# A change to a kernel

A Trainium2 kernel in raw Bass for eight cores. Each change is traced through the code before it is run; then its result is given, and at the end why.

## The inputs

From the reference program:

~~~python
D_MODEL = 1024
BATCH = 8
SEQ = 2048
DEPTH = 1
DEC_BATCH = 128
DEC_SEQ = 1
PAST_LEN = 16384
PAGE_SIZE = 128
D_CONV = D_MODEL
CONV_WIDTH = 31
D_POOL = D_MODEL
POOL_WINDOWS = (2, 4, 8, 16)
POOL_GROUPS = len(POOL_WINDOWS)
POOL_GW = D_POOL // POOL_GROUPS
POOL_MAX = 16
D_FF = ((8 * D_MODEL // 3 + 127) // 128) * 128
N_MOD = 9
D_IN = 2 * D_CONV + D_POOL + 2 * D_MODEL
DN_ALPHA = (2.0 * DEPTH) ** 0.25
DN_BETA = (8.0 * DEPTH) ** -0.25
FFN_RES = 0.5
LN_EPS = 1e-5
kernel_name = "gated_conv_pool_macaron_decoder_step"
def setup_inputs(seed: int = 0) -> dict:
    key = jax.random.key(seed)
    ks = jax.random.split(key, 32)
    f32 = jnp.float32
    def nrm(k, shape, scale):
        return jax.random.normal(k, shape, f32) * scale
    def gain(k, shape):
        return 1.0 + 0.05 * jax.random.normal(k, shape, f32)
    L = DEPTH
    return {
        "x_prompt": nrm(ks[0], (BATCH, SEQ, D_MODEL), 1.0),
        "x_sample": nrm(ks[1], (DEC_BATCH, DEC_SEQ, D_MODEL), 1.0),
        "state_conv": nrm(ks[2], (L, DEC_BATCH, CONV_WIDTH - 1, D_CONV), 0.5),
        "state_pool": nrm(ks[3], (L, DEC_BATCH, POOL_MAX - 1, D_POOL), 1.0),
        "c_prompt": nrm(ks[4], (BATCH, D_MODEL), 1.0),
        "c_sample": nrm(ks[5], (DEC_BATCH, D_MODEL), 1.0),
        "w_ada": nrm(ks[6], (L, D_MODEL, N_MOD * D_MODEL), 0.5 * D_MODEL ** -0.5),
        "b_ada": nrm(ks[7], (L, N_MOD * D_MODEL), 0.01),
        "ffn1_w_in": nrm(ks[8], (L, D_MODEL, 2 * D_FF), D_MODEL ** -0.5),
        "ffn1_w_out": nrm(ks[9], (L, D_FF, D_MODEL), DN_BETA * D_FF ** -0.5),
        "ln1_g": gain(ks[10], (L, D_MODEL)),
        "ln1_b": nrm(ks[11], (L, D_MODEL), 0.02),
        "w_in": nrm(ks[12], (L, D_MODEL, D_IN), D_MODEL ** -0.5),
        "conv_w": nrm(ks[13], (L, CONV_WIDTH, D_CONV), CONV_WIDTH ** -0.5),
        "conv_b": nrm(ks[14], (L, D_CONV), 0.02),
        "conv_ln_g": gain(ks[15], (L, D_CONV)),
        "conv_ln_b": nrm(ks[16], (L, D_CONV), 0.02),
        "w_conv_out": nrm(ks[17], (L, D_CONV, D_MODEL), D_CONV ** -0.5),
        "pool_w": nrm(ks[18], (L, POOL_GROUPS, POOL_GW, POOL_GW), POOL_GW ** -0.5),
        "pool_scale": 1.0 + 0.1 * jax.random.normal(ks[19], (L, D_POOL), f32),
        "w_pool_out": nrm(ks[20], (L, D_POOL, D_MODEL), D_POOL ** -0.5),
        "w_out": nrm(ks[21], (L, D_MODEL, D_MODEL), DN_BETA * D_MODEL ** -0.5),
        "ln2_g": gain(ks[22], (L, D_MODEL)),
        "ln2_b": nrm(ks[23], (L, D_MODEL), 0.02),
        "ffn2_w_in": nrm(ks[24], (L, D_MODEL, 2 * D_FF), D_MODEL ** -0.5),
        "ffn2_w_out": nrm(ks[25], (L, D_FF, D_MODEL), DN_BETA * D_FF ** -0.5),
        "ln3_g": gain(ks[26], (L, D_MODEL)),
        "ln3_b": nrm(ks[27], (L, D_MODEL), 0.02),
    }
~~~

## The kernel

This version passes the check below. Parts that the changes do not touch are left out, as marked.

~~~python
import numpy as np
from contextlib import ExitStack
import concourse.bass as bass
import concourse.mybir as mybir
from concourse.bass_utils import run_bass_kernel_spmd
F32 = mybir.dt.float32
BF16 = mybir.dt.bfloat16
AF = mybir.ActivationFunctionType
ALU = mybir.AluOpType
AX = mybir.AxisListType
D = 1024
KC = 8
DFF = 2816
FC = 22
NP = 1024
SW = 16
EPS = 1e-5
ALPHA = 2.0 ** 0.25
EPS_DN = EPS / (ALPHA * ALPHA)
# ... lines 20 to 33 stand in the diff
class Grp:
    def __init__(self, name, w, nb):
        self.name = name
        self.W = w
        self.NB = nb
        self.tiles = [(c, nb) for c in range(0, w, nb)]
        self.nt = len(self.tiles)
        self.s = w > NP
# ... lines 42 to 53 left out
def rect(x):
# ... lines 55 to 59 left out
    p0, f0 = divmod(x.offset, row)
    hi = f0 + 1
    for st, n in dims[1:]:
        hi += st * (n - 1)
    return (x.tensor.name, p0, p0 + dims[0][1], f0 * es, hi * es)
class Sched:
    ENGS = ("pe", "act", "dve", "pool", "sp")
# ... lines 67 to 71 left out
    def add(self, eng, fn, reads=(), writes=(), dma_sem=None, n_dma=0):
        deps = []
        seen = set()
        op = Op(eng, fn, deps)
        def push(o):
            if id(o) not in seen:
                seen.add(id(o))
                deps.append(o)
        rr = [rect(x) for x in reads]
        ww = [rect(x) for x in writes]
        for n, p0, p1, b0, b1 in rr:
            for r in self.rec.get(n, ()):
                if r[5] and r[0] < p1 and p0 < r[1] and r[2] < b1 and b0 < r[3]:
                    push(r[4])
        for n, p0, p1, b0, b1 in ww:
            keep = []
            for r in self.rec.get(n, ()):
                if r[0] < p1 and p0 < r[1] and r[2] < b1 and b0 < r[3]:
                    push(r[4])
                    if p0 <= r[0] and r[1] <= p1 and b0 <= r[2] and r[3] <= b1:
                        continue
                keep.append(r)
            self.rec[n] = keep
        if dma_sem is not None:
            c = self.dma_counts.get(dma_sem, 0) + 16 * n_dma
            self.dma_counts[dma_sem] = c
            op.dma_sem = dma_sem
            op.dma_val = c
        for n, p0, p1, b0, b1 in rr:
            lst = self.rec.setdefault(n, [])
            if dma_sem is None:
                lst[:] = [r for r in lst if r[5] or r[4].eng != eng or r[4].dma_sem is not None
                          or (r[0], r[1], r[2], r[3]) != (p0, p1, b0, b1)]
            lst.append((p0, p1, b0, b1, op, False))
        for n, p0, p1, b0, b1 in ww:
            self.rec.setdefault(n, []).append((p0, p1, b0, b1, op, True))
        self.ops[eng].append(op)
        self.all_ops.append(op)
        return op
# ... lines 111 to 123 left out
    def emit(self, eng, handle, prog_sems, dma_sems):
        waited = {}
        for op in self.ops[eng]:
            need = {}
            for d in op.deps:
                if d.dma_sem is not None:
                    key, val, sem = ("dma", d.dma_sem), d.dma_val, dma_sems[d.dma_sem]
# ... lines 131 to 139 left out
            ins = op.fn(handle)
            if op.marked:
                ins.then_inc(prog_sems[eng], 1)
class Background:
    def __init__(self):
        self.gens = []
    def add(self, g):
        self.gens.append(g)
    def step(self, n=1):
        for _ in range(n):
            while self.gens:
# ... lines 151 to 155 left out
    def drain(self):
        while self.gens:
            self.step()
def build_program():
    nc = bass.Bass("TRN2", target_bir_lowering=False)
    S = Sched()
    bg = Background()
    def din(name, shape):
        return nc.dram_tensor(name, list(shape), F32, kind="ExternalInput").ap()
    def dout(name, shape):
        return nc.dram_tensor(name, list(shape), F32, kind="ExternalOutput").ap()
    def dscr(name, shape, dt):
        return nc.dram_tensor(name, list(shape), dt, kind="Internal").ap()
    x_d = {"a": din("x_a", [KC, 128, GA.W]), "b": din("x_b", [KC, 128, GB.W])}
    sconv = din("sconv", [SW, 30, D])
    spool = din("spool", [SW, 15, D])
    sconvT = din("sconvT", [KC, 128, SW * 30])
    spoolT = din("spoolT", [KC, 128, SW * 15])
    c_all = din("c_all", [128, KC * 17])
    w_ada = din("w_ada", [18, 128, SLOT])
    ba_d = din("b_ada", [128, 72])
    pv_d = din("pvec", [128, 80])
    ffn_in_w = [din("ffn1_w_in", [11, 128, SLOT]), din("ffn2_w_in", [11, 128, SLOT])]
    ffn_out_w = [din("ffn1_w_out", [KC, 128, FC * 128]), din("ffn2_w_out", [KC, 128, FC * 128])]
    w_in = din("w_in", [10, 128, SLOT])
    w_co = din("w_conv_out", [2, 128, SLOT])
    w_po = din("w_pool_out", [2, 128, SLOT])
# ... lines 183 to 189 stand in the diff
    invc_d = din("invc", [128, 64])
    y_d = {"a": dout("y_a", [KC, 128, NP + SW]), "b": dout("y_b", [KC, 128, NP])}
    ncp_d = dout("ncp", [128, KC * 32])
    npp_d = dout("npp", [128, KC * NQ * UH])
    gls_d = dout("gls_o", [128, KC * SW])
    ups_d = dout("ups_o", [128, KC * SW])
    ncs_d = dout("ncs", [SW, 29, D])
    nps_d = dout("nps", [SW, 14, D])
# ... lines 198 to 212 stand in the diff
        cws = sb("cws", [128, KC, 31])
# ... lines 214 to 220 stand in the diff
        VS = sb("VS", [128, NG * (GHAL + NM)], BF16)
        ring = sb("ring", [128, NSLOT, SLOT], BF16)
        scr = [sb("scr0", [128, GA.W]), sb("scr1", [128, GA.W])]
# ... lines 224 to 230 stand in the diff
        gls = sb("gls", [128, KC, SW])
        ups = sb("ups", [128, KC, SW])
        ctx = sb("ctx", [128, KC, SW])
# ... lines 234 to 256 stand in the diff
        def dma(eng, sem, pairs, reads, writes, **kw):
            SEMS.setdefault(sem, None)
            def fn(e):
                ins = None
                for (dst, src) in pairs:
                    ins = e.dma_start(out=dst, in_=src, **kw)
                    ins.then_inc(SEMS[sem], 16)
                return ins
            return S.add(eng, fn, reads=reads, writes=writes, dma_sem=sem, n_dma=len(pairs))
        def dk(name, i):
            return (name, 0, 1, i, i + 1)
        def aps(*xs):
            return [x for x in xs if not isinstance(x, (int, float))]
        def act(out, in_, func, bias=0.0, scale=1.0):
            S.add("act", lambda e: e.activation(out=out, in_=in_, func=func, bias=bias, scale=scale),
                  reads=[in_] + aps(bias, scale), writes=[out])
        def tt(out, in0, in1, op, eng="dve"):
            S.add(eng, lambda e: e.tensor_tensor(out=out, in0=in0, in1=in1, op=op), reads=[in0, in1], writes=[out])
        def stt(out, in0, scalar, in1, op0, op1):
            S.add("dve", lambda e: e.scalar_tensor_tensor(out=out, in0=in0, scalar=scalar, in1=in1, op0=op0, op1=op1),
                  reads=[in0, in1] + aps(scalar), writes=[out])
        def tsc(out, in0, s1, s2, op0, op1):
            S.add("dve", lambda e: e.tensor_scalar(out=out, in0=in0, scalar1=s1, scalar2=s2, op0=op0, op1=op1),
                  reads=[in0] + aps(s1, s2), writes=[out])
        def cpy(out, in_, eng="dve"):
            S.add(eng, lambda e: e.tensor_copy(out=out, in_=in_), reads=[in_], writes=[out])
        def mset(out, v, eng="dve"):
            S.add(eng, lambda e: e.memset(out, v), writes=[out])
        def pb(b, g):
            return ps[:, 3 * b:3 * b + g.nt, 0:g.NB]
        def pbs(b):
            return ps[:, 3 * b + 2, 328:344]
        def P3(ap, g):
            return ap.rearrange("p (t n) -> p t n", n=g.NB)
        def mm(outs, lhs, rhs, nk, order=None, mid=None):
            order = list(range(nk)) if order is None else list(order)
            for i, k in enumerate(order):
                lt, rt = lhs(k), rhs(k)
                if mid is not None and i == nk // 2:
                    mid()
                def fn(e, i=i, lt=lt, rt=rt):
                    ins = None
                    for o, c0, n in outs:
                        ins = e.matmul(o, lt, rt[:, c0:c0 + n], start=(i == 0), stop=(i == nk - 1))
                    return ins
                S.add("pe", fn, reads=[lt] + [rt[:, c0:c0 + n] for _, c0, n in outs], writes=[o for o, _, _ in outs])
# ... lines 303 to 305 left out
        def wblock(src, n=SLOT, key=()):
# ... lines 307 to 322 left out
        class Feed:
            def __init__(self, g, src, name, order, c0=0, n=None, slots=None, sem="xi"):
                n = g.W if n is None else n
                self.args = (g, src, name, order, c0, n, sem)
# ... lines 327 to 329 left out
            def load(self):
                g, src, name, order, c0, n, sem = self.args
                if self.at < len(order):
# ... lines 333 to 335 left out
                    dma("sp", sem + str(i), [(ap, src[oc][:, c0:c0 + n])], [dk(name, oc)], [ap])
# ... lines 337 to 342 left out
        def ada_block(i):
# ... lines 344 to 346 left out
            def fn(e):
                ins = None
                for m in range(4):
                    for k in range(KC):
                        ins = e.matmul(ps[:, bank, m * 17:(m + 1) * 17], v[:, k, m * 128:(m + 1) * 128], cT[:, k, :],
# ... lines 352 to 354 left out
            pieces = [(2 * i, 2, 0), (8 + 2 * i, 2, 34)] if i < 4 else [(4 * i, 4, 0)]
            for idx, n, o in pieces:
                src = ps[:, bank, o:o + n * 17].rearrange("p (m t) -> p m t", t=17)
# ... lines 358 to 360 left out
                if m in (1, 4, 7):
                    stt(dst, src, 1.0, bb, ALU.add, ALU.add)
                elif m in gate_f:
                    stt(dst, src, gate_f[m], bb, ALU.mult, ALU.add)
                else:
                    tt(dst, src, bb, ALU.add)
        def h_main(g, c, src, mb, eng):
            hh = h_t[g.name]
            if eng == "dve":
                tsc(hh[:, c, 0:NP], src[:, 0:NP], modp(mb + 1, c), modp(mb, c), ALU.mult, ALU.add)
            else:
                act(hh[:, c, 0:NP], src[:, 0:NP], AF.Identity, bias=modp(mb, c), scale=modp(mb + 1, c))
        def h_samp(g, c, src, mb):
            if g.s:
                hh = h_t[g.name]
                t = ts[:, 4 + c % 2, :]
                tt(t, src[:, NP:NP + SW], mods(mb + 1, c), ALU.mult)
                tt(hh[:, c, NP:NP + SW], t, mods(mb, c), ALU.add)
        def setup():
            dma("sp", "s_c", [(cin[:, :, :], c_all.rearrange("p (c t) -> p c t", t=17))], [], [cin[:, :, :]])
            dma("sp", "s_p", [(baT[:, :], ba_d[:, :]), (pT[:, :], pv_d[:, :])], [], [baT[:, :], pT[:, :]])
            for i in range(4):
                o = VB[:, 2 * i * GA.W:(2 * i + 2) * GA.W].rearrange("p (c n) -> p c n", c=2)
                dma("sp", "s_x%d" % i, [(o, x_d["a"][2 * i:2 * i + 2].rearrange("c p n -> p c n"))], [], [o])
            mset(ones_bf[:, :], 1.0 / D)
            mset(epsT[:, 0:1], EPS)
            mset(epsT[:, 1:2], EPS_DN)
            mset(h_t["a"][:, :, NP + SW:GA.W], 0.0)
            act(cT[:, :, :], cin[:, :, :], AF.Silu)
            for m, f in gate_f.items():
                b = baT[:, m * 8:(m + 1) * 8]
                S.add("dve", lambda e, b=b, f=f: e.tensor_scalar_mul(out=b, in0=b, scalar1=f), reads=[b], writes=[b])
            for i in range(4):
                ada_block(i)
                for c in (2 * i, 2 * i + 1):
# ... lines 396 to 415 stand in the diff
            for c in range(KC):
                h_main(GB, c, f.got[c], 0, "act")
                f.load()
                yield
        def sample_loads(src, n):
            o = VS[:, 0:2 * KC * n].bitcast(F32).rearrange("p (c n) -> p c n", n=n)
            dma("sp", "sx%d" % n, [(o, src.rearrange("c p n -> p c n"))], [], [o])
            return o
        def sample_conv_state(buf, c):
            a3 = buf[:, c, :].rearrange("p (s k) -> p s k", k=30)
            w = cws[:, c, 0:30].unsqueeze(1).to_broadcast([128, SW, 30])
            tt(a3, a3, w, ALU.mult)
            o = ctx[:, c, :]
            S.add("dve", lambda e: e.tensor_reduce(out=o, in_=a3, axis=AX.X, op=ALU.add), reads=[a3], writes=[o])
            b = pv("conv_b", c)
            S.add("dve", lambda e: e.tensor_scalar_add(out=o, in0=o, scalar1=b), reads=[o, b], writes=[o])
        def sample_pool_state(buf, c):
# ... lines 433 to 435 left out
            S.add("dve", lambda e: e.tensor_reduce(out=o, in_=a3, axis=AX.X, op=ALU.add), reads=[a3], writes=[o])
            if w > 2:
                S.add("dve", lambda e: e.tensor_scalar_mul(out=o, in0=o, scalar1=1.0 / w), reads=[o], writes=[o])
        def fold_loads():
            o = VS[:, FO:FO + SLOT].bitcast(F32)
            dma("sp", "s_pw", [(o, pool_w[:, :])], [], [o])
        def fold_scale():
            o = VS[:, FO:FO + SLOT].bitcast(F32)
            for i in range(8):
                f = 0.5 if i < 2 else 1.0
                tsc(poolw[:, i // 2, i % 2, :], o[:, i * 256:(i + 1) * 256], pv("pscale", i), f, ALU.mult, ALU.mult)
        def fold_src(half):
            o = 0 if half else FO
            return VS[:, o:o + SLOT]
        def fold_weight(half):
            dma("pool", "s_wp%d" % half, [(fold_src(half), w_po[half])], [], [fold_src(half)], max_dma_last_dim=8192)
        def fold_step(n):
# ... lines 453 to 455 left out
            gi, ic = divmod(c, 2)
            bk = ps[:, 6 + c % 2, :]
            def fn(e):
                ins = None
                for j in range(2):
                    ins = e.matmul(bk, poolw[:, gi, j, ic * 128:(ic + 1) * 128], wsrc[:, 2 * gi + j, :], start=(j == 0), stop=(j == 1))
# ... lines 462 to 484 left out
        def resid(g, pp, samp, oc, gm, x, r0=0, n=None, sums=True):
            n = g.W if n is None else n
            first, last = oc == 0, oc == KC - 1
            hh = h_t[g.name]
            v = chunk(VB, g, oc)[:, r0:r0 + n]
            nt, nb = pp.shape[1], pp.shape[2]
# ... lines 491 to 507 left out
            sq = scr[oc % 2][:, r0:r0 + n]
            act(sq, v, AF.Square)
            def later():
# ... lines 511 to 513 left out
                for i, a in ((0, v), (1, sq)):
                    acc = lnsum(g, i, r0, n)
                    src = held_first[0][i] if held_first[0] is not None else acc
# ... lines 517 to 542 left out
        def ln_stats(g, c0, n):
# ... lines 544 to 546 left out
            def st(e):
# ... lines 548 to 551 left out
        def finish_stats(p6, p7, ms, rs_):
            act(ms, p6, AF.Copy)
            act(rs_, p6, AF.Square)
            tt(rs_, p7, rs_, ALU.subtract)
# ... lines 556 to 558 left out
        def gen_ln(g, gname, bname, mod, dst, dname, tiles=None):
            tiles = g.tiles if tiles is None else tiles
# ... lines 561 to 565 left out
            ms, rs_ = mean_sb[:, r0:r0 + rn], rstd_sb[:, r0:r0 + rn]
# ... lines 567 to 571 left out
            for k in range(KC + 2):
                if mod is not None and k >= 2:
                    h_samp(g, k - 2, xs[k - 2], mod)
                if k < KC:
                    v = chunk(VB, g, k)[:, r0:r0 + rn]
                    tt(v, v, ms, ALU.subtract)
                    stt(v, v, pv(gname, k), rs_, ALU.mult, ALU.mult)
                c = k - 1
                if 0 <= c < KC:
                    v = chunk(VB, g, c)[:, r0:r0 + rn]
                    if mod is None:
                        act(v, v, AF.Identity, bias=pv(bname, c))
                        nn = min(rn, (NP + SW if g.s else NP) - r0)
                        dma("sp", "yo%d" % c, [(dst[c][:, r0:r0 + nn], v[:, 0:nn])], [v[:, 0:nn]], [dk(dname, c)])
                    else:
                        xs[c] = v
                        act(v, v, AF.Identity, bias=pv(bname, c))
                        dma("sp", "xo%d" % c, [(dst[c], v)], [v], [dk(dname, c)])
                        h_main(g, c, v, mod, "act")
                yield
        def pieces(b, g, c0, c1):
            out = []
            while c0 < c1:
                t, o = divmod(c0, g.NB)
                n = min(c1 - c0, g.NB - o)
                out.append((ps[:, 3 * b + t, o:o + n], c0, n))
                c0 += n
            return out
# ... lines 600 to 602 left out
        def mixer(g, x1name, x1src):
            first = g is GA
            hh = h_t[g.name]
            hrhs = lambda k: hh[:, k, :]
            def pooled(c):
                return pool3[:, c * g.W:(c + 1) * g.W]
            def siluln(c):
                return chunk(VS, g, c)
            def merged(c):
                return pool3[:, c * g.W:(c + 1) * g.W]
# ... lines 613 to 624 stand in the diff
                    ws[0] = wblock(w_in[2 + c // 4])
                    ws[1] = wblock(w_in[c // 4])
                o = (c % 4) * 128
                z = scr[c % 2][:, 0:g.W]
                for b in (0, 1):
                    v = sl(ws[b], KC, 512)
                    mm(bank(b, g), lambda k, v=v, o=o: v[:, k, o:o + 128], hrhs, KC)
                    if b == 0:
                        act(P3(z, g), pb(0, g), AF.Sigmoid)
                        if c > 0:
                            bg.step(1)
                st = glst[:, c % 2, :]
                if g.s:
                    n1 = 2 * g.NB
                    tt(st[:, 0:n1].rearrange("p (t n) -> p t n", n=g.NB), ps[:, 3:5, 0:g.NB], z[:, 0:n1].rearrange("p (t n) -> p t n", n=g.NB), ALU.mult)
                    tt(st[:, n1:NP], ps[:, 5, 0:NP - n1], z[:, n1:NP], ALU.mult)
# ... lines 641 to 678 stand in the diff
            gb_w = [wblock(w_in[8]), wblock(wp_dr[0], key=[wpk(0)])]
            if first:
                for b in range(2):
                    mset(UPQ[:, 3 * b, :, 0:UH], 0.0)
            for i, c in enumerate(UORD):
                gi = c // 2
                w = POOL_W[gi]
                us = ublk[c // 4]
                v = sl(us, KC, 512)
                o = (c % 4) * 128
                b = i % 2
                mm(bank(b, g), lambda k, v=v, o=o: v[:, k, o:o + 128], hrhs, KC)
                U, P, Q = UPQ[:, 3 * b], UPQ[:, 3 * b + 1], UPQ[:, 3 * b + 2]
# ... lines 692 to 700 stand in the diff
                act(uhalo[:, c, :, :], U[:, :, NM:UR], AF.Copy)
# ... lines 702 to 737 stand in the diff
                v = sl(s, KC, 512)
                cc = oc % 4
                mm(bank(0, g), lambda k: v[:, k, cc * 128:(cc + 1) * 128], hrhs, KC)
# ... lines 741 to 773 stand in the diff
                stt(csb[:, :, :], gls[:, :, :], 1.0, cws[:, :, 30:31].to_broadcast([128, KC, SW]), ALU.mult, ALU.mult)
                tt(csb[:, :, :], csb[:, :, :], ctx[:, :, :], ALU.add)
                cpy(sbf[:, :, 0, :], csb[:, :, :])
                tt(sbf[:, :, 1, :], csb[:, :, :], csb[:, :, :], ALU.mult)
                so = ps[:, 7, 0:32]
                def fn(e):
                    ins = None
                    for c in range(KC):
                        ins = e.matmul(so, ones_bf[:, :], sbf[:, c].rearrange("p a n -> p (a n)"), start=(c == 0), stop=(c == KC - 1))
                    return ins
                S.add("pe", fn, reads=[sbf[:, :, :, :], ones_bf[:, :]], writes=[so])
                t0, t1 = ts[:, 0, :], ts[:, 1, :]
                cpy(t0, so[:, 0:16])
                tt(t1, t0, t0, ALU.mult)
                tt(t1, so[:, 16:32], t1, ALU.subtract)
                rstd_of(t1, 0)
                yield
                b3 = lambda t: t.unsqueeze(1).to_broadcast([128, KC, SW])
                p3 = lambda nm: pT[:, PV[nm] * 8:PV[nm] * 8 + 8].unsqueeze(2).to_broadcast([128, KC, SW])
                cs = csb[:, :, :]
                tt(cs, cs, b3(t0), ALU.subtract)
                tt(cs, cs, b3(t1), ALU.mult)
                tt(cs, cs, p3("cln_g"), ALU.mult)
                tt(cs, cs, p3("cln_b"), ALU.add)
                so2 = VS[:, 0:KC * g.W].rearrange("p (c n) -> p c n", n=g.W)[:, :, NP:NP + SW]
                act(so2, cs, AF.Silu)
# ... lines 800 to 802 left out
            def gated(w_g0, wy, rhs_fn, order, gate_b, w0=None):
                for half in range(2):
                    s_g, s_y = w0 if w0 and half == 0 else (wblock(w_in[w_g0 + half]), wy(half))
                    vy = sl(s_y, KC, 512)
                    for cc in range(4):
                        oc = half * 4 + cc
# ... lines 809 to 834 left out
        def tail(g, f, gm, src, name):
# ... lines 836 to 854 left out
            for part, (r0, rn) in enumerate(parts):
                feed = feeds[part]
                for oc in range(KC):
                    v = wsl[oc].rearrange("p (k n) -> p k n", n=128)
                    bk = 3 * (oc % 2) + part if part < 2 else (2, 5, 0, 3, 1, 4)[oc % 6]
# ... lines 860 to 960 left out
        S.finalize()
        prog_sems = {k: es.enter_context(nc.semaphore("prog_" + k)) for k in Sched.ENGS}
        for n in list(SEMS):
            SEMS[n] = es.enter_context(nc.semaphore("d_" + n))
        with nc.Block() as block:
            @block.tensor
            def _(e):
                S.emit("pe", e, prog_sems, SEMS)
            @block.scalar
            def _(e):
                S.emit("act", e, prog_sems, SEMS)
            @block.vector
            def _(e):
                S.emit("dve", e, prog_sems, SEMS)
            @block.gpsimd
            def _(e):
                S.emit("pool", e, prog_sems, SEMS)
            @block.sync
            def _(e):
                S.emit("sp", e, prog_sems, SEMS)
                for n, total in S.dma_counts.items():
                    e.wait_ge(SEMS[n], total)
# ... lines 983 to 998 stand in the diff
    return np.ascontiguousarray(w.reshape(k // 128, 128, n // cw, cw).transpose(2, 1, 0, 3).reshape(n // cw, 128, (k // 128) * cw))
def _tile_ffn(w):
    a = w.reshape(KC, 128, 2, 11, 256).transpose(3, 1, 0, 2, 4)
    return np.ascontiguousarray(a.reshape(11, 128, SLOT))
def _fm(v):
    return np.ascontiguousarray(v.reshape(-1, 128).T)
def make_in_maps(x_prompt, x_sample, state_conv, state_pool, c_prompt, c_sample,
                 w_ada, b_ada, ffn1_w_in, ffn1_w_out, ln1_g, ln1_b,
                 w_in, conv_w, conv_b, conv_ln_g, conv_ln_b, w_conv_out,
                 pool_w, pool_scale, w_pool_out, w_out, ln2_g, ln2_b,
                 ffn2_w_in, ffn2_w_out, ln3_g, ln3_b):
    f = lambda a: np.ascontiguousarray(np.asarray(a, dtype=np.float32))
    mask, bones, invc = _consts()
# ... lines 1012 to 1025 stand in the diff
    order = []
    for i in range(4):
        order += [2 * i, 2 * i + 1, 8 + 2 * i, 8 + 2 * i + 1]
    order += list(range(16, 72))
    wa = wa[:, cols[order].reshape(-1)]
    pw = f(pool_w)[0].transpose(0, 2, 1).reshape(4, 2, 128, 256).transpose(2, 0, 1, 3).reshape(128, 2048)
    shared = {
        "w_ada": _tile_w(wa, 512), "b_ada": _fm(f(b_ada)[0]), "pvec": np.ascontiguousarray(pvec),
        "ffn1_w_in": _tile_ffn(f(ffn1_w_in)[0]), "ffn2_w_in": _tile_ffn(f(ffn2_w_in)[0]),
        "ffn1_w_out": _tile_w(f(ffn1_w_out)[0], 128), "ffn2_w_out": _tile_w(f(ffn2_w_out)[0], 128),
        "w_in": _tile_w(f(w_in)[0], 512), "w_conv_out": _tile_w(f(w_conv_out)[0], 512),
# ... lines 1037 to 1043 stand in the diff
    sc, sp = f(state_conv)[0], f(state_pool)[0]
    cp, cs = f(c_prompt), f(c_sample)
    in_maps = []
    for i in range(8):
        m = dict(shared)
        xg = xp[i].reshape(2, NM, NQ, KC, 128).transpose(0, 3, 4, 2, 1).reshape(2, KC, 128, NP)
        sl = slice(16 * i, 16 * i + 16)
        xa = np.zeros((KC, 128, GA.W), np.float32)
        xa[:, :, 0:NP] = xg[0]
        xa[:, :, NP:NP + SW] = xs[sl, 0, :].T.reshape(KC, 128, SW)
        m["x_a"] = xa
        m["x_b"] = np.ascontiguousarray(xg[1])
        m["sconv"] = np.ascontiguousarray(sc[sl])
        m["spool"] = np.ascontiguousarray(sp[sl])
        m["sconvT"] = np.ascontiguousarray(sc[sl].transpose(2, 0, 1).reshape(KC, 128, SW * 30))
        m["spoolT"] = np.ascontiguousarray(sp[sl].transpose(2, 0, 1).reshape(KC, 128, SW * 15))
        call = np.concatenate([cp[i:i + 1], cs[sl]], axis=0)
        m["c_all"] = np.ascontiguousarray(call.T.reshape(KC, 128, 17).transpose(1, 0, 2).reshape(128, KC * 17))
        in_maps.append(m)
    return in_maps
def kernel(**inputs):
# ... lines 1065 to 1068 left out
    res = run_bass_kernel_spmd(nc, in_maps, core_ids=list(range(8)))
    R = res.results
    yp, ys, ncp, npp, ncs, nps = [], [], [], [], [], []
    for i in range(8):
        r = R[i]
        ya, yb = r["y_a"], r["y_b"]
# ... lines 1075 to 1084 stand in the diff
        nps.append(np.concatenate([r["nps"], u1], axis=1))
    c = lambda a: np.ascontiguousarray(a).astype(np.float32)
    return (c(np.stack(yp, axis=0)), c(np.concatenate(ys, axis=0)), c(np.stack(ncp, axis=0)[None]),
            c(np.stack(npp, axis=0)[None]), c(np.concatenate(ncs, axis=0)[None]), c(np.concatenate(nps, axis=0)[None]))
~~~

## The check

Each version is built for the chip and then run in the instruction-level simulator with its race detector on. The run must end, and the outputs must be finite and agree with the reference within bounds. A version can fail by a data race, a semaphore race, a deadlock, NaN or inf, wrong values, a read of memory that it has not written, or a refusal by the build. The simulator fills memory that was never written with NaN and refuses most reads of bytes that still belong to an earlier tile. The race detector takes semaphore waits and drains, with what follows from them, as order. Queue order serves between TensorE's matmuls and transposes, except in the row-tile case below; on another engine it does not order a compute instruction's write after an earlier compute instruction's read, whatever the distance. It also counts as data races, when nothing orders them, two engines on one PSUM bank and 32-partition quadrant, reads included; two matmuls from different row tiles of one tiling mode into one bank and quadrant; and two Pool instructions in which different Q7 cores both read or both write the same 16 partitions, the cores being counted from each operand's start partition. A wait on an engine's compute instruction covers its earlier compute instructions. Most reads of SBUF or PSUM bytes last written under another tensor's name are refused, padding included.

## Change 1, to the kernel above

~~~diff
--- before.py
+++ after.py
@@ -20,14 +20,15 @@
 POOL_W = (2, 4, 8, 16)
 NSLOT = 4
 SLOT = 4096
-NQ = 4
-NM = 256
-NG = 32
-ND = 9
-GHAL = 8
-UH = 6
+NQ = 8
+NM = 128
+NG = 64
+ND = 5
+GHAL = 4
+UH = 4
 UR = UH + NM
-NTOEP = 7
+NTOEP = 12
+TW = ND * 128
 FO = 4352
 PV = {n: i for i, n in enumerate(
     ["ln1_g", "ln1_b", "ln2_g", "ln2_b", "ln3_g", "ln3_b", "conv_b", "cln_g", "cln_b", "pscale"])}
@@ -183,7 +184,7 @@
     w_o = din("w_out", [2, 128, SLOT])
     pool_w = din("pool_w", [128, 2048])
     cws_d = din("conv_ws", [128, KC * 31])
-    cwv_d = din("conv_wv", [128, NG * 36])
+    cwv_d = din("conv_wv", [128, NG * ND * NQ])
     cpv_d = din("conv_pv", [128, 3 * NG])
     mask_d = din("mask", [128, 128])
     bo_d = din("bones", [128, 128])
@@ -198,15 +199,14 @@
     xr_d = {(n, i): dscr("xr%d%s" % (i, n), [KC, 128, g.W], F32)
             for n, g in (("a", GA), ("b", GB)) for i in (1, 2)}
     wp_dr = dscr("wp_dr", [2, 128, SLOT], BF16)
-    tp_dr = dscr("tp_dr", [NG, 128, 36 * 32], BF16)
+    tp_dr = dscr("tp_dr", [NG // 2, 128, 2 * TW], BF16)
     es = ExitStack()
     with es:
         def sb(name, shape, dt=F32):
             return es.enter_context(nc.sbuf_tensor(name, list(shape), dt))
         ones_bf = sb("ones_bf", [128, 128], BF16)
         bones = sb("bones_sb", [128, 128], BF16)
-        mask = sb("mask_sb", [128, 32, 4], BF16)
-        cwv = sb("cwv", [128, NG, 36], BF16)
+        mask = sb("mask_sb", [128, 128 // NQ, NQ], BF16)
         cpv = sb("cpv", [128, 3, NG])
         pT = sb("pT", [128, 80])
         baT = sb("baT", [128, 72])
@@ -214,7 +214,7 @@
         modT = sb("modT", [128, 72, 17])
         cin = sb("cin", [128, KC, 17])
         cT = sb("cT", [128, KC, 17], BF16)
-        invc = sb("invc_sb", [128, 4, 4, 4])
+        invc = sb("invc_sb", [128, 4, NQ, 16 // NQ])
         epsT = sb("epsT", [128, 2])
         h_t = {"a": sb("hA", [128, KC, GA.W], BF16), "b": sb("hB", [128, KC, GB.W], BF16)}
         VB = sb("VB", [128, KC * GA.W])
@@ -224,7 +224,7 @@
         XS = sb("XS", [128, 3, GA.W])
         mean_sb = sb("mean_sb", [128, GA.W])
         rstd_sb = sb("rstd_sb", [128, GA.W])
-        R = sb("R", [128, 22976], BF16)
+        R = sb("R", [128, 23072], BF16)
         poolw = sb("poolw", [128, 4, 2, 256], BF16)
         ghalo = sb("ghalo", [128, NG, GHAL], BF16)
         uhalo = sb("uhalo", [128, KC, NQ, UH])
@@ -234,23 +234,24 @@
         mpv = sb("mpv", [128, KC, SW])
         csb = sb("csb", [128, KC, SW])
         sbf = sb("sbf", [128, KC, 2, SW], BF16)
-        ncp_sb = sb("ncp_sb", [128, KC, NQ, 8])
+        ncp_sb = sb("ncp_sb", [128, KC, NQ, 32 // NQ])
         ts = sb("ts", [128, 6, SW])
         ps = es.enter_context(nc.psum_tensor("ps", [128, 8, 512], F32))
         def hid(g, j):
             return R[:, j * g.W:(j + 1) * g.W]
         pool3 = R[:, 0:8352]
-        UPQ = R[:, 8352:8352 + 12576].bitcast(F32).rearrange("p (b q n) -> p b q n", b=6, q=NQ)
-        glst = R[:, 20928:22976].rearrange("p (s n) -> p s n", s=2)
-        scb = R[:, 20928:21952].rearrange("p (t a n) -> p t a n", t=2, a=2)
-        slst = R[:, 18848:22944].rearrange("p (s g n) -> p s g n", s=4, g=4)
+        UPQ = R[:, 8352:8352 + 12672].bitcast(F32).rearrange("p (b q n) -> p b q n", b=6, q=NQ)
+        glst = R[:, 21024:23072].rearrange("p (s n) -> p s n", s=2)
+        scb = R[:, 21024:22048].rearrange("p (t a n) -> p t a n", t=512 // NM, a=2)
+        slst = R[:, 18848:22944].rearrange("p (s g n) -> p s g n", s=4, g=NQ)
         GP = VS[:, :].rearrange("p (g n) -> p g n", n=GHAL + NM)
-        tst = VS[:, 0:7 * 1152].rearrange("p (s n) -> p s n", n=1152)
+        tst = VS[:, 0:6 * 2 * TW].rearrange("p (s n) -> p s n", n=2 * TW)
+        cwv = h_t["b"][:, :, :].rearrange("p c n -> p (c n)")[:, 0:NG * ND * NQ].rearrange("p (g n) -> p g n", g=NG)
         conv = VB[:, 0:8192].rearrange("p (g n) -> p g n", n=NM)
         sqc = [scr[i // 2][:, (i % 2) * 512:(i % 2) * 512 + 512] for i in range(4)]
         xs_bf = XS[:, :, :].rearrange("p s n -> p (s n)").bitcast(BF16)
-        toep = [xs_bf[:, i * 1152:(i + 1) * 1152] for i in range(5)] + [
-            poolw[:, :, :, :].rearrange("p a b n -> p (a b n)")[:, 0:1152], cwv[:, :, :].rearrange("p g n -> p (g n)")]
+        pw_bf = poolw[:, :, :, :].rearrange("p a b n -> p (a b n)")
+        toep = [xs_bf[:, i * TW:(i + 1) * TW] for i in range(9)] + [pw_bf[:, i * TW:(i + 1) * TW] for i in range(3)]
         def chunk(base, g, c):
             return base[:, c * g.W:(c + 1) * g.W]
         SEMS = {}
@@ -396,20 +397,21 @@
                     h_main(GA, c, chunk(VB, GA, c), 0, "dve")
                     h_samp(GA, c, chunk(VB, GA, c), 0)
         def consts_early():
-            dma("pool", "s_w", [(mask[:, :, :], mask_d.rearrange("p (c q) -> p c q", q=4)),
-                                (cwv[:, :, :], cwv_d.rearrange("p (g n) -> p g n", n=36))],
+            dma("pool", "s_w", [(mask[:, :, :], mask_d.rearrange("p (c q) -> p c q", q=NQ)),
+                                (cwv[:, :, :], cwv_d.rearrange("p (g n) -> p g n", g=NG))],
                 [], [mask[:, :, :], cwv[:, :, :]])
             dma("sp", "s_k", [(cws[:, :, :], cws_d.rearrange("p (c k) -> p c k", k=31)),
                               (cpv[:, :, :], cpv_d.rearrange("p (r g) -> p r g", g=NG)),
-                              (invc[:, :, :, :], invc_d.rearrange("p (g q m) -> p g q m", g=4, q=4))],
+                              (invc[:, :, :, :], invc_d.rearrange("p (g q m) -> p g q m", g=4, q=NQ))],
                 [], [cws[:, :, :], cpv[:, :, :], invc[:, :, :, :]])
         def consts_late():
             dma("pool", "s_v", [(bones[:, :], bo_d[:, :])], [], [bones[:, :]])
         def build_toep(gi):
-            o = tst[:, gi % 7, :]
-            tt(o.rearrange("p (d c q) -> p d c q", d=ND, q=4), mask[:, :, :].unsqueeze(1).to_broadcast([128, ND, 32, 4]),
-               cwv[:, gi, :].rearrange("p (d q) -> p d q", q=4).unsqueeze(2).to_broadcast([128, ND, 32, 4]), ALU.mult)
-            dma("sp", "tw%d" % (gi % 7), [(tp_dr[gi], o)], [o], [dk("tp_dr", gi)])
+            o = tst[:, gi % 6, :]
+            n = 128 // NQ
+            tt(o.rearrange("p (d c q) -> p d c q", c=n, q=NQ), mask[:, :, :].unsqueeze(1).to_broadcast([128, 2 * ND, n, NQ]),
+               cwv[:, 2 * gi:2 * gi + 2, :].rearrange("p g (d q) -> p (g d) q", q=NQ).unsqueeze(2).to_broadcast([128, 2 * ND, n, NQ]), ALU.mult)
+            dma("sp", "tw%d" % (gi % 6), [(tp_dr[gi], o)], [o], [dk("tp_dr", gi)])
         def gen_h0b():
             f = Feed(GB, x_d["b"], "x_b", list(range(KC)), slots=[XS[:, 0, 0:GB.W], XS[:, 1, 0:GB.W]])
             f.fill()
@@ -613,12 +615,13 @@
             mset(GP[:, :, 0:GHAL], 0.0) if first else cpy(GP[:, :, 0:GHAL], ghalo[:, :, :])
             def glu_move(c):
                 st = glst[:, c % 2, :]
-                pairs = [(GP[:, 4 * c + i, GHAL:], st[32 * i:32 * i + 32, :].rearrange("c (q m) -> c q m", q=NQ)) for i in range(4)]
-                dma("sp", "gr%d" % (c % 2), pairs, [st], [GP[:, 4 * c:4 * c + 4, GHAL:]])
+                n = 128 // NQ
+                pairs = [(GP[:, NQ * c + i, GHAL:], st[n * i:n * i + n, :].rearrange("c (q m) -> c q m", q=NQ)) for i in range(NQ)]
+                dma("sp", "gr%d" % (c % 2), pairs, [st], [GP[:, NQ * c:NQ * c + NQ, GHAL:]])
             def tload(gi):
                 if gi < NG:
                     o = toep[gi % NTOEP]
-                    dma("sp", "tl%d" % (gi % NTOEP), [(o, tp_dr[gi])], [dk("tp_dr", gi)], [o])
+                    dma("sp", "tl%d" % (gi % NTOEP), [(o, tp_dr[gi // 2][:, (gi % 2) * TW:(gi % 2 + 1) * TW])], [dk("tp_dr", gi // 2)], [o])
             ws = {}
             for c in range(KC):
                 if c % 4 == 0:
@@ -641,38 +644,38 @@
                     tt(gls[:, c, :], pbs(1), z[:, NP:NP + SW], ALU.mult)
                 else:
                     tt(P3(st, g), pb(1, g), P3(z, g), ALU.mult)
-                    tt(ncp_sb[:, c, :, :], pb(1, g).rearrange("p t (q n) -> p (t q) n", n=NM)[:, :, NM - 8:NM],
-                       z.rearrange("p (q n) -> p q n", n=NM)[:, :, NM - 8:NM], ALU.mult)
+                    tt(ncp_sb[:, c, :, :], pb(1, g).rearrange("p t (q n) -> p (t q) n", n=NM)[:, :, NM - 32 // NQ:NM],
+                       z.rearrange("p (q n) -> p q n", n=NM)[:, :, NM - 32 // NQ:NM], ALU.mult)
                 glu_move(c)
-                if c < NTOEP:
-                    tload(c)
+                for t in range(12 * c // 8, 12 * (c + 1) // 8):
+                    tload(t)
                 bg.step(1)
             bg.drain()
             s1, s2 = mean_sb[:, 0:512], rstd_sb[:, 0:512]
+            UG = 512 // NM
             def conv_unit(u):
                 bk = 6 + u % 2
-                def cmm(e):
-                    ins = None
-                    for t in range(2):
-                        gi = 2 * u + t
+                for t in range(UG):
+                    gi = UG * u + t
+                    def cmm(e, gi=gi, t=t):
+                        ins = None
                         for d in range(ND):
                             ins = e.matmul(ps[:, bk, t * NM:(t + 1) * NM], toep[gi % NTOEP][:, d * 128:(d + 1) * 128],
                                            GP[:, gi, GHAL - d:GHAL - d + NM], start=(d == 0), stop=(d == ND - 1))
-                    return ins
-                S.add("pe", cmm, reads=[toep[(2 * u + t) % NTOEP] for t in range(2)] + [GP[:, 2 * u:2 * u + 2, :]],
-                      writes=[ps[:, bk, :]])
-                tload(2 * u + NTOEP)
-                tload(2 * u + NTOEP + 1)
+                        return ins
+                    S.add("pe", cmm, reads=[toep[gi % NTOEP], GP[:, gi, :]], writes=[ps[:, bk, :]])
+                for t in range(UG):
+                    tload(UG * u + t + NTOEP)
                 sq = sqc[u % 4]
-                for t in range(2):
-                    gi = 2 * u + t
+                for t in range(UG):
+                    gi = UG * u + t
                     act(conv[:, gi, :], ps[:, bk, t * NM:(t + 1) * NM], AF.Identity, bias=cpv[:, 0, gi:gi + 1])
-                    act(sq[:, t * NM:(t + 1) * NM], ps[:, bk, t * NM:(t + 1) * NM], AF.Square, bias=cpv[:, 0, gi:gi + 1])
+                cu = lambda w: conv[:, UG * w:UG * w + UG, :].rearrange("p t n -> p (t n)")
+                act(sq, cu(u), AF.Square)
                 if u == 0:
                     return
-                cu = lambda w: conv[:, 2 * w:2 * w + 2, :].rearrange("p t n -> p (t n)")
-                l2 = lambda a: a.rearrange("p (t n) -> p t n", t=2)
-                last = u == NG // 2 - 1
+                l2 = lambda a: a.rearrange("p (t n) -> p t n", t=UG)
+                last = u == NG // UG - 1
                 for acc, cur, z0, eng, i in ((s1, cu(u), cu(0), "dve", 0), (s2, sq, sqc[0], "dve", 1)):
                     tt(scb[:, :, i, :] if last else l2(acc), l2(z0 if u == 1 else acc), l2(cur), ALU.add, eng=eng)
             ublk = {1: wblock(w_in[5]), 0: wblock(w_in[4])}
@@ -692,9 +695,19 @@
                 if not first:
                     act(U[:, :, 0:UH], uhalo[:, c, :, :], AF.Copy)
                 if g.s:
-                    for q in range(NQ):
-                        for ap, cc, n in pieces(b, g, q * NM, (q + 1) * NM):
-                            act(U[:, q, UH + cc - q * NM:UH + cc - q * NM + n], ap, AF.Copy)
+                    for t, nb in g.tiles:
+                        cc, end = t, min(t + nb, NP)
+                        while cc < end:
+                            q, m = divmod(cc, NM)
+                            src = ps[:, 3 * b + t // nb, cc - t:]
+                            nq = (end - cc) // NM if m == 0 else 0
+                            if nq:
+                                act(U[:, q:q + nq, UH:UR], src[:, 0:nq * NM].rearrange("p (q n) -> p q n", n=NM), AF.Copy)
+                                cc += nq * NM
+                            else:
+                                n = min(NM - m, end - cc)
+                                act(U[:, q, UH + m:UH + m + n], src[:, 0:n], AF.Copy)
+                                cc += n
                     act(ups[:, c, :], pbs(b), AF.Copy)
                 else:
                     act(U[:, :, UH:UR], pb(b, g).rearrange("p t (q n) -> p (t q) n", n=NM), AF.Copy)
@@ -702,36 +715,38 @@
                 pl = pooled(c)
                 pl4 = pl[:, 0:NP].rearrange("p (q n) -> p q n", n=NM)
                 if w == 2:
-                    tt(pl4[:, 1:4], U[:, 0:3, UH:UR], U[:, 1:4, UH:UR], ALU.subtract)
-                    tt(pl4[:, 0], U[:, 3, UH - 1:UR - 1], U[:, 0, UH:UR], ALU.subtract)
+                    tt(pl4[:, 1:NQ], U[:, 0:NQ - 1, UH:UR], U[:, 1:NQ, UH:UR], ALU.subtract)
+                    tt(pl4[:, 0], U[:, NQ - 1, UH - 1:UR - 1], U[:, 0, UH:UR], ALU.subtract)
                     if first:
                         mset(pl4[:, 0, 0:1], 0.0)
                     if g.s:
                         tt(pl[:, NP:NP + SW], mpv[:, c, :], ups[:, c, :], ALU.subtract)
                 else:
-                    tt(P[:, 1:4, 2:UR], U[:, 1:4, 2:UR], U[:, 0:3, 2:UR], ALU.add)
-                    tt(P[:, 0, 2:UR], U[:, 0, 2:UR], U[:, 3, 1:UR - 1], ALU.add)
-                    tt(Q[:, 2:4, 3:UR], P[:, 2:4, 3:UR], P[:, 0:2, 3:UR], ALU.add)
-                    tt(Q[:, 0:2, 3:UR], P[:, 0:2, 3:UR], P[:, 2:4, 2:UR - 1], ALU.add)
+                    def wsum(o, a, lo, sh):
+                        tt(o[:, sh:NQ, lo:UR], a[:, sh:NQ, lo:UR], a[:, 0:NQ - sh, lo:UR], ALU.add)
+                        tt(o[:, 0:sh, lo:UR], a[:, 0:sh, lo:UR], a[:, NQ - sh:NQ, lo - 1:UR - 1], ALU.add)
+                    wsum(P, U, 1, 1)
+                    wsum(Q, P, 2, 2)
                     Sb = Q
                     if w >= 8:
-                        tt(P[:, :, 4:UR], Q[:, :, 4:UR], Q[:, :, 3:UR - 1], ALU.add)
+                        wsum(P, Q, 3, 4)
                         Sb = P
                     if w >= 16:
-                        tt(Q[:, :, UH:UR], P[:, :, UH:UR], P[:, :, UH - 2:UR - 2], ALU.add)
+                        tt(Q[:, :, UH:UR], P[:, :, UH:UR], P[:, :, UH - 1:UR - 1], ALU.add)
                         Sb = Q
                     stt(pl4, Sb[:, :, UH:UR], 1.0 / w, U[:, :, UH:UR], ALU.mult, ALU.subtract)
                     if first:
-                        t16 = ts[:, 2, :].rearrange("p (q m) -> p q m", q=4)
-                        tt(t16, Sb[:, :, UH:UH + 4], invc[:, gi], ALU.mult)
-                        tt(pl4[:, :, 0:4], t16, U[:, :, UH:UH + 4], ALU.subtract)
+                        nm = 16 // NQ
+                        t16 = ts[:, 2, :].rearrange("p (q m) -> p q m", q=NQ)
+                        tt(t16, Sb[:, :, UH:UH + nm], invc[:, gi], ALU.mult)
+                        tt(pl4[:, :, 0:nm], t16, U[:, :, UH:UH + nm], ALU.subtract)
                     if g.s:
                         stt(pl[:, NP:NP + SW], ups[:, c, :], 1.0 / w - 1.0, mpv[:, c, :], ALU.mult, ALU.add)
                 if i > 0:
                     conv_unit(2 * i - 2)
                     conv_unit(2 * i - 1)
-            conv_unit(NG // 2 - 2)
-            conv_unit(NG // 2 - 1)
+            conv_unit(NG // UG - 2)
+            conv_unit(NG // UG - 1)
             if first:
                 cpy(ghalo[:, :, :], GP[:, :, NM:NM + GHAL])
             def gate_mm(oc, s):
@@ -741,33 +756,35 @@
                 act(P3(scr[oc % 2][:, 0:g.W], g), pb(0, g), AF.Tanh, scale=0.5)
             def conv_stats(e):
                 ins = None
-                for t in range(2):
-                    ins = e.matmul(ps[:, 6, :], bones[:, :], scb[:, t].rearrange("p a n -> p (a n)"), start=(t == 0), stop=(t == 1))
+                for t in range(UG):
+                    ins = e.matmul(ps[:, 6, 0:2 * NM], bones[:, :], scb[:, t].rearrange("p a n -> p (a n)"), start=(t == 0), stop=(t == UG - 1))
                 return ins
             ms, rsd = mean_sb[:, 512:512 + NM], rstd_sb[:, 512:512 + NM]
             def conv_norm():
-                S.add("pe", conv_stats, reads=[scb[:, :, :, :], bones[:, :]], writes=[ps[:, 6, :]])
-                finish_stats(ps[:, 6, 0:NM], ps[:, 6, NM:512], ms, rsd)
+                S.add("pe", conv_stats, reads=[scb[:, :, :, :], bones[:, :]], writes=[ps[:, 6, 0:2 * NM]])
+                finish_stats(ps[:, 6, 0:NM], ps[:, 6, NM:2 * NM], ms, rsd)
                 rstd_of(rsd, 0)
             def gen_convln():
                 conv_norm()
                 yield
-                b2 = lambda a: a.unsqueeze(1).to_broadcast([128, 2, NM])
-                for k in range(NG // 2 + 1):
-                    if k < NG // 2:
-                        cu = conv[:, 2 * k:2 * k + 2, :]
+                b2 = lambda a: a.unsqueeze(1).to_broadcast([128, UG, NM])
+                nch = 128 // NQ
+                for k in range(NG // UG + 1):
+                    if k < NG // UG:
+                        cu = conv[:, UG * k:UG * k + UG, :]
                         tt(cu, cu, b2(ms), ALU.subtract)
                         tt(cu, cu, b2(rsd), ALU.mult)
                     u = k - 1
                     if u >= 0:
                         c = u // 2
-                        for t in range(2):
-                            gi = 2 * u + t
-                            act(slst[:, c % 4, gi % 4, :], conv[:, gi, :], AF.Silu, bias=cpv[:, 2, gi:gi + 1], scale=cpv[:, 1, gi:gi + 1])
+                        for t in range(UG):
+                            gi = UG * u + t
+                            act(slst[:, c % 4, gi % NQ, :], conv[:, gi, :], AF.Silu, bias=cpv[:, 2, gi:gi + 1], scale=cpv[:, 1, gi:gi + 1])
                         if u % 2 == 1:
                             s_ = slst[:, c % 4]
                             d_ = siluln(c)[:, 0:NP]
-                            dma("sp", "sw%d" % (c % 4), [(d_[32 * i:32 * i + 32, :].rearrange("c (q m) -> c q m", q=NQ), s_[:, i, :]) for i in range(4)], [s_], [d_])
+                            dma("sp", "sw%d" % (c % 4), [(d_[nch * i:nch * i + nch, :].rearrange("c (q m) -> c q m", q=NQ), s_[:, i, :])
+                                                         for i in range(NQ)], [s_], [d_])
                     yield
             bg.add(gen_convln())
             def gen_sample_conv():
@@ -983,16 +1000,16 @@
     return nc
 _NC_CACHE = {}
 def _consts():
-    mask = np.zeros((128, 32, 4), np.float32)
+    mask = np.zeros((128, 128 // NQ, NQ), np.float32)
     bones = np.zeros((128, 128), np.float32)
     for p in range(128):
-        mask[p, p // 4, :] = 1.0
-        bones[p, p % 4::4] = 1.0 / D
-    invc = np.zeros((128, 4, 4, 4), np.float32)
+        mask[p, p // NQ, :] = 1.0
+        bones[p, p % NQ::NQ] = 1.0 / D
+    invc = np.zeros((128, 4, NQ, 16 // NQ), np.float32)
     for g, w in enumerate(POOL_W):
-        for q in range(4):
-            for m in range(4):
-                invc[:, g, q, m] = 1.0 / min(w, 4 * m + q + 1)
+        for q in range(NQ):
+            for m in range(16 // NQ):
+                invc[:, g, q, m] = 1.0 / min(w, NQ * m + q + 1)
     return mask.reshape(128, 128), bones, invc.reshape(128, 64)
 def _tile_w(w, cw):
     k, n = w.shape
@@ -1012,14 +1029,14 @@
     pvec = np.concatenate([_fm(f(v)[0]) for v in
                            (ln1_g, ln1_b, ln2_g, ln2_b, ln3_g, ln3_b, conv_b, conv_ln_g, conv_ln_b, pool_scale)], axis=1)
     cw = f(conv_w)[0]
-    V = np.zeros((32, 4, NG, ND, 4), np.float32)
-    for p in range(4):
+    V = np.zeros((128 // NQ, NQ, NG, ND, NQ), np.float32)
+    for p in range(NQ):
         for d in range(ND):
-            for q in range(4):
-                k = 30 - 4 * d - q + p
+            for q in range(NQ):
+                k = 30 - NQ * d - q + p
                 if 0 <= k <= 30:
-                    V[:, p, :, d, q] = cw[k].reshape(NG, 32).T
-    poly = lambda v: np.repeat(f(v)[0].reshape(NG, 32).T, 4, axis=0)
+                    V[:, p, :, d, q] = cw[k].reshape(NG, 128 // NQ).T
+    poly = lambda v: np.repeat(f(v)[0].reshape(NG, 128 // NQ).T, NQ, axis=0)
     cpv = np.concatenate([poly(conv_b), poly(conv_ln_g), poly(conv_ln_b)], axis=1)
     wa = f(w_ada)[0]
     cols = np.arange(9 * D).reshape(72, 128)
@@ -1037,7 +1054,7 @@
         "w_pool_out": _tile_w(f(w_pool_out)[0], 512), "w_out": _tile_w(f(w_out)[0], 512),
         "pool_w": np.ascontiguousarray(pw),
         "conv_ws": np.ascontiguousarray(cw.reshape(31, KC, 128).transpose(2, 1, 0).reshape(128, KC * 31)),
-        "conv_wv": np.ascontiguousarray(V.reshape(128, NG * 36)), "conv_pv": np.ascontiguousarray(cpv),
+        "conv_wv": np.ascontiguousarray(V.reshape(128, NG * ND * NQ)), "conv_pv": np.ascontiguousarray(cpv),
         "mask": mask, "bones": bones, "invc": invc,
     }
     xp, xs = f(x_prompt), f(x_sample)
@@ -1075,10 +1092,10 @@
         yg = np.stack([ya[:, :, 0:NP], yb], axis=0).reshape(2, KC, 128, NQ, NM)
         yp.append(yg.transpose(0, 4, 3, 1, 2).reshape(2 * NP, D))
         ys.append(ya[:, :, NP:NP + SW].reshape(D, SW).T[:, None, :])
-        t = r["ncp"].reshape(128, KC, NQ, 8).transpose(3, 2, 1, 0).reshape(32, D)
+        t = r["ncp"].reshape(128, KC, NQ, 32 // NQ).transpose(3, 2, 1, 0).reshape(32, D)
         ncp.append(t[2:])
-        t = r["npp"].reshape(128, KC, NQ, UH).transpose(3, 2, 1, 0).reshape(4 * UH, D)
-        npp.append(t[4 * UH - 15:])
+        t = r["npp"].reshape(128, KC, NQ, UH).transpose(3, 2, 1, 0).reshape(NQ * UH, D)
+        npp.append(t[NQ * UH - 15:])
         g1 = r["gls_o"].reshape(128, KC, SW).transpose(2, 1, 0).reshape(SW, 1, D)
         u1 = r["ups_o"].reshape(128, KC, SW).transpose(2, 1, 0).reshape(SW, 1, D)
         ncs.append(np.concatenate([r["ncs"], g1], axis=1))
~~~

### Trace

1. The hunks, in the diff's order.
   - Constants: NQ 8, NM 128, NG 64, ND 5, GHAL 4, UH 4, UR 132, NTOEP 12, TW 640.
   - DRAM: `cwv_d` has 64·5·8 = 2560 columns; `tp_dr` is [32,128,1280].
   - SBUF: the `cwv` tensor goes and its name becomes a view of `hB`. R grows; UPQ, glst, scb, slst, tst and toep are cut anew.
   - `consts_early` and `build_toep`: new shapes, two groups per call, semaphores tw0 to tw5.
   - `glu_move` and `tload`: eight pieces, half of a tp_dr row, semaphores tl0 to tl11.
   - Mixer: ncp slice, tload schedule, conv_unit with four groups per bank, U copies, pool sums, conv stats, conv LN.
   - Host: masks, V, poly, ncp and npp decoding.

2. Do the taps fit in five blocks? `k = 30 - NQ * d - q + p` gives a lag of 8d+q−p. Lag 30 with p=7, q=0 would need d=37/8, so d=4 is the last, and d=5 gives k ≤ −3. The oldest read is `GP[:, gi, GHAL - d:...]` with d=4, columns 0 to 127 of 132. ND=5 and GHAL=4 are exact.

3. Partition layout. V is (16,8,64,5,8), so partition = ch·8+p. `mask[p, p // NQ, :]` selects the same channel, giving column ch·8+q. `poly` repeats each channel 8 times, and `bones[p, p % NQ::NQ]` sums one phase. `glu_move` sends `st[16i:16i+16]` viewed as (c q m), 16·8·128, into 128 partitions of `GP[:, 8c+i, 4:132]`, so partition ch·8+q again. The source keeps its partitions in dim 0 and steps q along the row, which is the form the Trainium skill's DMA rules ask for. The return path in gen_convln, `d_[16i:16i+16]` from `s_[:, i, :]`, is the inverse, with gi%8 = 4(u%2)+t. Layouts agree.

4. R's cut. UPQ is 6·8·132 fp32 = 12672 bf16 elements, so 8352 to 21024. glst is 21024 to 23072, the end of R. scb is 4·2·128 = 1024 elements, to 22048. slst is 4·8·128 = 4096, to 22944. hid needs 22·1044 = 22968. The overlaps of slst with UPQ and scb are byte ranges of the tensor R, which `rect` compares, so a write waits for earlier readers. SBUF in total: −2304 for cwv, +192 R, +256 uhalo, +384 cpv; it shrinks.

5. VS stays 64·132 = 8448. tst is 6·1280 = 7680. toep takes 9·640 = 5760 of XS's 6264 and 3·640 = 1920 of poolw's 2048. All fit.

6. build_toep. `o` is 10·16·8 = 1280 elements. The second input, `"p g (d q) -> p (g d) q"`, is 10×8 and contiguous, broadcast over 16. The first 640 elements are group 2gi, which is what `tload` takes with `(gi % 2) * TW`. Does the caller still fit? It must run gi 0 to 31. The call lines are left out; the old NG was 32 and two groups per call keep that count at 32. A loop written with NG would run past the tensor, but no printed line shows one.

7. Does cwv in hB live long enough? It needs 2560 of 8192 columns. `h_main(GB, c, f.got[c], 0, "act")` in gen_h0b overwrites hB, so build_toep's reads must be added before that. Both are under the tensor name hB, so a race cannot occur whatever the order: the ACT write waits for the recorded DVE reads. If the order of adding were reversed, weights would be wrong. The lines that fix the order are left out; it stays an open risk rather than a finding.

8. Are toep slots loaded before an earlier user of XS or poolw is added? `range(12*c//8, 12*(c+1)//8)`: c=0 loads 0; c=1 loads 1,2; c=2 loads 3; c=3 loads 4,5; c=6 loads 9; c=7 loads 10,11. XS reached after c=1 is 1920 elements against the old 2304, after c=3 3840 against 4608. poolw is first touched at c=6 instead of 5. Nothing in XS or in poolw's first 1152 columns is touched earlier, so fold's reads of those columns keep at least their old place. The tp_dr rows read (gi//2) are also no later than before.

9. conv_unit, u=0: four chains in bank 6, columns 0, 128, 256, 384, each five matmuls. A later chain's start clears the bank's written-bits, but per the Trainium skill's PSUM page not its data, and the earlier chain is already complete. Each chain declares `writes=[ps[:, bk, :]]`, so every ACT read depends on the last chain and TensorE never writes beside that reader. Unit 2 writes bank 6 after the four read records, which have distinct rectangles and all stay. `gi=gi, t=t` bind the closure. `tload(4u+t+12)` reuses slot gi%12 just after its reader; the last, u=12, asks for 64 and is skipped.

10. `act(sq, cu(u), AF.Square)` reads what ACT just wrote. Is that same-engine order waited for? Part of emit is left out, but gen_ln's `act(v, v, AF.Identity...)` followed by `h_main(..., "act")` reading v is the same pattern, and add pushes the dependency for any engine. conv already holds the bias, so the square is the same value.

11. Accumulation: u=1 adds cu(0)+cu(1); u=15 writes scb's four t slices. conv_stats adds four 256-column products into `ps[:, 6, 0:256]`; mean is columns 0–127, square 128–255. Calls: i=1..7 give units 0..13, then 14 and 15. Complete.

12. U copy for GA, NB=348. Tile 0: U[0:2] from 0–255, then q=2, 92 columns. Tile 348: 36 columns finish q=2, U[3:5], then 56 of q=5. Tile 696, end 1024: 72 finish q=5, then U[6:8] from offset 72. All 1024 are covered once.

13. Pool sums. P valid from column 1 (reads U 0), Q from 2 (reads P 1), P again from 3 (reads Q 2), the final Q from 4 reads P 3. Shifts of 1, 2, 4 phases and one column of 8 give windows 2, 4, 8, 16. invc uses 8m+q+1 with m<2, covering 16 positions. Halo U[:, :, 128:132] is the last four columns. No unwritten column is read.

14. Outputs: ncp takes the last 4 columns of 8 phases, 32 rows, `t[2:]`; npp 32 rows, `t[17:]`, 15. Semaphores grow by five tl and lose one tw.

15. No printed line fails. The riskiest new access is cwv inside hB; the shared tensor name in `rect` closes the race, while its order before gen_h0b and the number of build_toep calls rest on left-out lines. The forecast is a pass.

Verdict before the run: it passes the check (chance of passing: 79 in 100).

### Result

The version passed the check. It also gave the right result on a Trainium2 chip.

## Why change 1 passed

A near version failed with a data race:

~~~text
PsumBankConflict: PSUM bank conflict (core 0): Activation READ(ps) and the earlier PE WRITE(ps) both use PSUM bank 6, partitions 0-31, and nothing orders them: the earlier instruction is PE instruction #3710 and engine Activation is only synchronized with PE instructions through #3695.
Prior Instruction I-4049 :  PE Matmult out=[dt.float32@ps_set+3456:[[4096, 128], [1, 128]]] in=[dt.bfloat16@VS_set+396:[[8448, 128], [1, 128]], dt.bfloat16@XS_set+2432:[[6264, 128], [1, 128]]] start_tensor_calc=False stop_tensor_calc=True tile_size=(128, 128) tile_position=(0, 0)  update:S[prog_pe]++1
[cut]
~~~

From that version to this one:

~~~diff
--- before.py
+++ after.py
@@ -658,6 +658,11 @@
                 for t in range(UG):
                     gi = UG * u + t
-                    mm([(ps[:, bk, t * NM:(t + 1) * NM], 0, NM)], lambda d, gi=gi: toep[gi % NTOEP][:, d * 128:(d + 1) * 128],
-                       lambda d, gi=gi: GP[:, gi, GHAL - d:GHAL - d + NM], ND)
+                    def cmm(e, gi=gi, t=t):
+                        ins = None
+                        for d in range(ND):
+                            ins = e.matmul(ps[:, bk, t * NM:(t + 1) * NM], toep[gi % NTOEP][:, d * 128:(d + 1) * 128],
+                                           GP[:, gi, GHAL - d:GHAL - d + NM], start=(d == 0), stop=(d == ND - 1))
+                        return ins
+                    S.add("pe", cmm, reads=[toep[gi % NTOEP], GP[:, gi, :]], writes=[ps[:, bk, :]])
                 for t in range(UG):
                     tload(UG * u + t + NTOEP)
~~~

The place most easily broken is one PSUM bank shared by four conv chains that ScalarE then reads quarter by quarter. What keeps it right is `S.add("pe", cmm, reads=[toep[gi % NTOEP], GP[:, gi, :]], writes=[ps[:, bk, :]])`: each chain claims the whole bank. The read of quarter t=0 therefore overlaps the record of the fourth chain and waits for it, and a wait covers earlier matmuls. The next unit's write to that bank likewise depends on all four reads.

In the near version `mm` declared only `writes=[o for o, _, _ in outs]`, 128 columns. `add` compares the byte ranges that `rect` returns, so a read of quarter 0 depended on chain 0 alone. The message fits: the output at 3456 is 6·512 + 384, so bank 6, t=3; VS+396 is 3·132 + 0, so gi=3, d=4; XS+2432 is 3·640 + 4·128. That is the last matmul of unit 0's fourth chain. PE #3710 minus #3695 is 15, three chains of five, so ScalarE had waited only for chain 0's end. The ScalarE instruction is not printed; likely it is the first `act(conv[:, gi, :], ...)`.

The rule comes from the message and the Trainium skill's PSUM page: two engines on one bank and quadrant collide even at disjoint columns. The version here also passed on a chip; the near version on a chip is not run.

The trace in hindsight. Step 9 decided it, by the whole-bank `writes=[ps[:, bk, :]]`, although step 15 ranked cwv inside hB as riskier.

False in step 9: "the last, u=12, asks for 64 and is skipped". Unit 12 asks for 4·12+12 = 60 to 63, which are loaded; unit 13 asks for 64 first.

Left-out lines carried step 6 (the number of `build_toep` calls), step 7 (their place before gen_h0b) and part of step 10 (waits in `emit`). The pass settles these for this build: the conv outputs came out right, so the Toeplitz rows were built fully and from intact weights, and the Square's read of `conv` was ordered.

To carry over. When a change packs more accumulation groups into one PSUM bank under a byte-range dependency tracker, check that every group declares the whole bank as written, so that a reader of one slice waits for the matmuls into the others.
